# A change to a kernel

A Trainium2 kernel in raw Bass. Each change is traced through the code before it is run; then its result is given, and at the end why.

## The inputs

From the reference program:

~~~python
D_MODEL = 1024
BATCH = 1
SEQ = 512
DEPTH = 1
CTX_LEN = 256
GRID_W = 64
FOURIER_W = 512
FOURIER_GROUPS = 8
RWKV_W = D_MODEL - FOURIER_W
HEAD = 64
N_HEADS = RWKV_W // HEAD
N_DIR = 2
DECAY_RANK = 64
ICLR_RANK = 64
GATE_RANK = 128
D_FF = 2816
RWKV_PROJ_W = 3 * RWKV_W + N_DIR * DECAY_RANK + N_DIR * ICLR_RANK + GATE_RANK
PROJ_W = FOURIER_W + RWKV_PROJ_W
NORM_EPS = 1e-6
GN_EPS = 64e-5
KK_EPS = 1e-12
N_HEADS_2 = 8
HEAD_DIM = 64
D_ATT = N_HEADS_2 * HEAD_DIM
WIN_ROWS_MAX = 8
WIN_COLS = 16
D_CONV = 512
CONV_WIDTH = 31
N_GROUPS = 4
EXPERTS_PER_GROUP = 8
N_EXPERTS = N_GROUPS * EXPERTS_PER_GROUP
TOP_K_IN_GROUP = 2
D_EXPERT = 512
MOE_BLOCK = 128
NEG_INF = -1e30
Q0 = 0
K0 = Q0 + D_ATT
V0 = K0 + D_ATT
GLU0 = V0 + D_ATT
GA0 = GLU0 + 2 * D_CONV
GB0 = GA0 + D_MODEL
D_IN = GB0 + D_MODEL
_drawn_inputs = setup_inputs
def setup_inputs(seed=0):
    out = dict(first_inputs(seed))
    for name, value in second_inputs(seed + 1).items():
        if name != "x":
            out[name + "_2"] = value
    return out
def setup_inputs(seed=0):
    import zlib
    import numpy as np
    out = dict(_drawn_inputs(seed))
    spreads = {}
    factors = {'ctx': 3.136,
     'c_ctx': 5.579,
     'norm1_g': 2.714,
     'norm2_g': 3.098,
     'decay_w2': 8.0,
     'iclr_a2': 5.759,
     'k_k': 8.0,
     'k_a': 5.389,
     'gn_g': 8.0,
     'gn_b': 8.0,
     'fourier_g': 4.579,
     'ffn_conv_b': 6.745,
     'ctx_2': 3.907,
     'b_mod_2': 6.845,
     'norm_mix_2': 8.0,
     'rpb_2': 8.0,
     'conv_b_2': 8.0,
     'conv_ln_g_2': 8.0,
     'conv_ln_b_2': 8.0,
     'norm_ffn_2': 4.977,
     'b_router_group_2': 8.0,
     'b_router_expert_2': 8.0,
     'final_norm_2': 2.832}
    for name, (base, spread) in spreads.items():
        noise = np.random.default_rng([zlib.crc32(name.encode()), seed]).standard_normal(out[name].shape)
        drawn = base * np.exp(spread * noise) if base else spread * noise
        out[name] = jnp.asarray(drawn.astype(out[name].dtype))
    for name, factor in factors.items():
        out[name] = (out[name] * factor).astype(out[name].dtype)
    return out
~~~

## The kernel

This version passes the check below. Parts that the changes do not touch are left out, as marked.

~~~python
import numpy as np
import concourse.bass as bass
import concourse.mybir as mybir
from concourse.alu_op_type import AluOpType as ALU
ACT = mybir.ActivationFunctionType
F32 = mybir.dt.float32
I32 = mybir.dt.int32
U32 = mybir.dt.uint32
AX = mybir.AxisListType.X
ADD, SUB, MUL, MAX = ALU.add, ALU.subtract, ALU.mult, ALU.max
P = 128
D, KD = 1024, 8
SEQ, CTX = 512, 256
ALL = CTX + SEQ
GRID_W, ROWS = 64, SEQ // 64
CH, KC = 512, 4
HEAD = 64
CHUNK = 64
N_CTX, N_CHUNK = CTX // CHUNK, ALL // CHUNK
# ... lines 20 to 34 left out
BLOCK, SPAN = 16, 32
WINDOW, BIAS_OF = (0, 8, 24, 32), (0, 1, 1, 2)
def columns(fields):
    at, out = 0, {}
# ... lines 39 to 42 left out
FIELDS = [
# ... lines 44 to 46 left out
    ("b_mod", 48), ("norm_mix", 8), ("norm_ffn", 8),
    ("conv2_w", 31 * 4), ("conv2_b", 4), ("ln_g", 4), ("ln_b", 4), ("router_b", 36),
# ... lines 49 to 55 stand in the diff
def tiled(w, cols):
    k, m = w.shape
# ... lines 58 to 64 left out
def shape_constants():
    c = np.zeros((P, N_CONST), np.float32)
    p = np.arange(P)
    c[:, CAT["ident"]:][:, :128] = np.eye(P)
    c[:, CAT["ones"]:][:, :128] = 1
    c[:, CAT["head_ones"]:][:, :128] = p[:, None] // HEAD == p[None] // HEAD
# ... lines 71 to 79 stand in the diff
    c[:, CAT["upto"]:][:, :128] = (p[:, None] // CHUNK == p[None] // CHUNK) & (p[:, None] <= p[None])
    c[p, CAT["head_sum"] + 6 + p // HEAD] = 1
    for ct in range(4):
        c[:, CAT["head_spread"] + P * ct:][:, :P] = p[:, None] % 32 == 2 * ct + p[None] // HEAD
    c[:, CAT["before"]:][:, :128] = p[:, None] < p[None]
    for y in range(3):
        of, at = p[:, None] % BLOCK + (0, 16, 48)[y], np.arange(SPAN)[None] + (0, 8, 32)[y]
        start = np.clip(of - 8, 0, GRID_W - 16)
        c[:, CAT["window_neg"] + SPAN * y:][:, :SPAN] = np.where((at >= start) & (at < start + 16), 0, NEG)
    c[:, CAT["iota"]:][:, :P] = np.arange(P)[None]
    c[:, CAT["over_at"]:][:, :7] = SUBROWS * np.arange(1, 8)[None]
    c[:, CAT["turn_at"]:][:, :N_COLS + 1] = P * np.arange(N_COLS + 1)[None]
# ... lines 92 to 111 left out
def window_bias(rpb):
    q, row, col = np.arange(P)[:, None, None, None], np.arange(ROWS)[None, None, :, None], np.arange(SPAN)[None, None, None, :]
# ... lines 114 to 116 left out
def lay_out(i):
# ... lines 118 to 139 left out
    for name, a, b in (("cc1", "c", "c_ctx"), ("cc2", "c_2", "c_ctx_2")):
        both = np.stack([one[a][0], one[b]])
# ... lines 142 to 170 left out
class Core:
    def __init__(self, nc, d, out):
        self.nc, self.d, self.out = nc, d, out
        self.mem = nc.alloc_sbuf_tensor("mem", [P, 53100], F32)
        self.psum = nc.alloc_psum_tensor("psum", [P, 4096], F32)
        self.bank = [self.psum[:, 512 * i:512 * i + 512] for i in range(8)]
        self.vec = self.mem[:, 0:N_COL]
        self.const = self.mem[:, N_COL:N_COL + N_CONST]
        at = N_COL + N_CONST
# ... lines 180 to 189 left out
        self.free_at = at
# ... lines 191 to 208 left out
    def c(self, name, i=0, n=128):
        return self.const[:, CAT[name] + i:CAT[name] + i + n]
    def at(self, words, n):
        assert self.free_at + words + n <= 53100, (self.free_at + words + n)
        return self.mem[:, self.free_at + words:self.free_at + words + n]
# ... lines 214 to 229 left out
    def send_weights(self, sp, upto=None):
# ... lines 231 to 259 left out
        last = pe.matmul(bank[g:g + 32, :], k.c("pick", 31 - j // 4, 32), x, start=j < 4, stop=j >= len(pieces) - 4, skip_group_check=True)
# ... lines 261 to 263 left out
        last = pe.matmul(bank[:, at + 16 * q:at + 16 * q + 8], rows[:, P * q:P * q + P], k.c("by_piece", 0, 8),
                         start=True, stop=True, skip_group_check=True)
# ... lines 266 to 281 left out
class Applied:
    def __init__(self, k, name, src, dst, parts, gain, shift, after=None):
        self.src, self.dst, self.parts, self.gain, self.shift, self.after = src, dst, parts, gain, shift, after
        self.done = k.sem(name + "_applied")
    def apply(self, act):
        for kt in range(KD):
            if self.after:
                act.wait_ge(self.after, kt + 1)
            for i, (a, n) in enumerate(self.parts):
                act.activation(self.dst[:, kt, a:a + n], self.src[:, kt, a:a + n], ACT.Identity, bias=self.shift(kt, i),
                               scale=self.gain(kt, i)).then_inc(self.done, 1)
# ... lines 293 to 374 left out
            dve.tensor_scalar(mod[:, 8:16], mod[:, 8:16], 1.0, None, ADD).then_inc(s["scale"], 1)
# ... lines 376 to 382 left out
    def __init__(self, k, name, work, stat, spread, tiles=KD, second=None, stat2=None):
# ... lines 384 to 387 left out
        self.root, self.inverse = k.at(work + 1024 * n, P), k.at(work + 1024 * n + P, P)
# ... lines 389 to 394 left out
        ins = act.activation(halved(out) if len(src.shape) == 3 else out, src, ACT.Square)
# ... lines 396 to 400 left out
        for n, bank in enumerate((self.stat, self.stat2) if self.second else (self.stat,)):
# ... lines 402 to 503 left out
def factor_stage(k, A, R, K, B, r, kf, kk, vf, bonus_v, chunk_decay, wd, ad, lora, w0_rows, landed, store, r_dram, r_stored, temps):
    nc = k.nc
    W4 = ALL // 4
    ring = lambda at, n: k.mem[:, k.ring_at + at:k.ring_at + at + n]
    sig = ring(0, 6144).rearrange("p (t d c) -> p t d c", t=6, d=2)
    squares = ring(6144, 2 * ALL).rearrange("p (n w) -> p n w", n=2)
    root, inverse = ring(7680, W4), ring(7680 + W4, W4)
# ... lines 511 to 523 left out
    with nc.Block("factors") as block:
# ... lines 525 to 645 left out
        def _(dve):
            def bonus(ct):
                dve.wait_ge(s["bonus_mm"], 2 * ct + 2)
                dve.tensor_tensor(bonus_v[:, ct], k.bank[4 + ct][:, :], vf[:, ct, CTX:ALL], MUL).then_inc(s["bonus"], 1)
# ... lines 650 to 652 left out
            dve.memset(e_upto[0][:, :, 0], 1.0).then_inc(s["ones"], 1)
            dve.wait_ge(s["root"], 1)
            dve.reciprocal(inverse, root).then_inc(s["inverse"], 1)
            dve.memset(e_upto[1][:, :, 0], 1.0).then_inc(s["ones"], 1)
# ... lines 657 to 663 left out
            for u, (ct, d) in enumerate(units):
# ... lines 665 to 672 left out
                dve.wait_ge(s["scale"], u + 1)
# ... lines 674 to 685 left out
                dve.tensor_tensor(K[:, d, ct], t2, e_inv[u % 2], MUL).then_inc(s["k_done"], 1)
                dve.wait_ge(s["kk_a"], u + 1)
                dve.tensor_tensor(B[:, d, ct], B[:, d, ct], e_inv[u % 2], MUL).then_inc(s["b_done"], 1)
# ... lines 689 to 691 left out
def solve_blocks(eng, x, n, tmp, step, count):
    for j in range(31):
# ... lines 694 to 696 left out
        eng.tensor_tensor(part, x[:, 0:j + 1, j:j + 1].broadcast_to(shape),
                          n[:, j + 1:32, j:j + 1].rearrange("p i o -> p o i").broadcast_to(shape), MUL).then_inc(step, 1)
# ... lines 699 to 717 stand in the diff
    x_dram = nc.dram_tensor("scan_inverse", [N_CHUNK, 32, 1024], F32, kind="Internal").ap()
    batch = lambda x, b: x[4 * b:4 * b + 4].rearrange("n q c -> (n q) c")
    block = lambda x, c, h, b: x[c].rearrange("(q h b) (r c) -> h b r q c", h=2, b=2, r=32)[h, b]
    part = lambda h, b: slice(64 * h + 32 * b, 64 * h + 32 * b + 32)
# ... lines 722 to 729 stand in the diff
    over = lambda x, n=8: x.rearrange("p (q t) -> p q t", q=1).broadcast_to([x.shape[0], n, x.shape[1]])
    eye, eye_right = k.c("eye64", 0, 64), k.c("eye64", 32, 32)
    latent = lambda p: max(0, p - N_CTX)
    both = [(q, h) for q in range(8) for h in range(2)]
    piece = lambda x, q, h, p: x[heads[h], q // 4, q % 4, 64 * p:64 * p + 64]
    all_r = R.rearrange("p d c t -> p (d c t)")
    dft_tokens = all_r.rearrange("p (x t n) -> p x t n", x=2, t=4)
    dft_channels = ring(7680, 256)
# ... lines 738 to 743 stand in the diff
        @block_.sync
        def _(sp):
# ... lines 746 to 753 left out
            def inverse_out(b, src, step, n):
                sp.wait_ge(s[step], n)
                sp.dma_start(batch(x_dram, b), src).then_inc(s["x_out"], 16)
# ... lines 757 to 763 stand in the diff
                    for b in range(2):
                        sp.dma_start(X[part(h, b), c % 4, :, 32 * b:32 * b + 32], block(x_dram, c, h, b)).then_inc(s[f"x_in{c % 4}"], 16)
# ... lines 766 to 770 left out
            sp.wait_ge(s["v_mm"], 12)
# ... lines 772 to 775 left out
            sp.wait_ge(s["mixed"], KC)
            sp.dma_start(mixed_dram, before_y).then_inc(s["mixed_out"], 16)
            sp.wait_ge(s["tokens_mm"], KC)
            sp.dma_start(R, r_dram).then_inc(s["r_in"], 16)
# ... lines 780 to 784 left out
            for c in range(5, 8):
                inverse_in(c)
# ... lines 787 to 793 stand in the diff
            sp.wait_ge(s["loaded"], 16 * len(loads))
        @block_.gpsimd
        def _(pool):
            pool.memset(ring(4096, 2048), 0.0).then_inc(s["zeroed"], 1)
            pool.wait_ge(s["v_mm"], 12)
            pool.dma_start(dft_channels, k.d["chan_dft"]).then_inc(s["dft"], 16)
            pool.dma_start(before_y, uf_dram).then_inc(s["dft"], 16)
            pool.wait_ge(r_stored, 128)
            for x in range(2):
                pool.dma_start(all_r[:, 2048 * x:2048 * x + 2048], k.d["seq_dft"][x]).then_inc(s["tables"], 16)
            for b in (1, 2):
                if b == 1:
                    pool.wait_ge(s["v_mm"], 12)
                else:
                    pool.wait_ge(s["x_out"], 32)
                pool.memset(xb_p, 0.0).then_inc(s["zeroed"], 1)
                pool.wait_ge(s["zeroed"], b + 1)
# ... lines 811 to 814 left out
        def _(pe):
# ... lines 816 to 820 left out
            def columns_v(i):
                d, n = divmod(i, 6)
                bank = (G1, G2, G3, G4)[i % 4]
                if i >= 4:
                    pe.wait_ge(s[("v_even", "v_odd")[i % 2]], i // 2 - 1)
                if i == 6:
                    pe.wait_ge(s["vr"], 8)
                for c in range(2):
                    for ct in range(KC):
                        for h in range(2):
                            src = vf[:, ct] if d == 0 else vr[ct]
# ... lines 832 to 847 stand in the diff
                    pe.wait_ge(s["x"], p - 1 if p < 4 else p)
                for q, h in both:
# ... lines 850 to 864 stand in the diff
            def inverse(p, q, h, bank):
                last = pe.matmul(bank[heads[h], 256 + 32 * q:288 + 32 * q], TT[heads[h], q], E[heads[h], q], start=True, stop=True,
                                 skip_group_check=True)
                if (q, h) == both[-1]:
                    last.then_inc(s["q_mm"], 1)
            def whole_inverse(p, bank):
# ... lines 871 to 906 stand in the diff
                at = (3, 5)[ct % 2] * 512
                for t in range(4):
                    last = pe.matmul(k.psum[:, at + 256 * t:at + 256 * t + 256], uf[:, ct, P * t:P * t + P], dft_channels,
                                     start=True, stop=True, skip_group_check=True)
                last.then_inc(s["channels_mm"], 1)
            def tokens(ct):
                pe.wait_ge(s["channels"], ct + 1)
                pe.wait_ge(s["tables"], 32)
                if ct >= 2:
                    pe.wait_ge(s["mixed"], ct - 1)
# ... lines 917 to 919 left out
                last.then_inc(s["tokens_mm"], 1)
            first_banks = (GL, GU, GS, GY)
            for c in range(4):
                lower(c, first_banks[c])
            for i in range(12):
                columns_v(i)
                if i == 3:
                    for c in range(4, 8):
                        pe.wait_ge(s["n"], c - 3)
# ... lines 929 to 941 stand in the diff
            channels(2)
            tokens(1)
            channels(3)
            tokens(2)
            pe.wait_ge(s["mixed"], 2)
            corner(0, GL)
            tokens(3)
# ... lines 949 to 962 stand in the diff
            pe.wait_ge(s["n"], 10)
# ... lines 964 to 1011 stand in the diff
                if p == 0:
# ... lines 1013 to 1015 left out
                if p >= 2:
                    act.wait_ge(s["s_mm"], p - 1)
                if p >= N_CTX + 2:
                    act.wait_ge(s["y_mm"], latent(p) - 1)
                act.wait_ge(s["v_even"], 6)
                act.wait_ge(s["v_odd"], 6)
# ... lines 1022 to 1040 stand in the diff
            for i in range(0, 12, 2):
                act.wait_ge(s["v_mm"], i + 1)
                act.activation(columns_of_v(i), turned_v(i), ACT.Copy).then_inc(s["v_even"], 1)
            def take_channels(ct):
                act.wait_ge(s["channels_mm"], ct + 1)
                if ct >= 2:
                    act.wait_ge(s["tokens_mm"], ct - 1)
                at = (3, 5)[ct % 2] * 512
                act.activation(parts[ct % 2].rearrange("p t m -> p (t m)"), k.psum[:, at:at + 1024], ACT.Copy).then_inc(s["channels"], 1)
# ... lines 1050 to 1056 stand in the diff
            take_channels(2)
            take_mixed(1)
            take_channels(3)
            take_mixed(2)
# ... lines 1061 to 1078 stand in the diff
        def _(dve):
            def take_n(c, bank):
                dve.wait_ge(s["l_mm"], c + 1)
# ... lines 1082 to 1097 stand in the diff
            dve.memset(S, 0.0).then_inc(s["s"], 1)
            dve.tensor_copy(TT[:, :, 32:64], over(eye_right)).then_inc(s["tt"], 1)
            dve.memset(xb_d, 0.0).then_inc(s["s_sum"], 1)
            def take_v(i):
                dve.wait_ge(s["v_mm"], i + 1)
                dve.tensor_copy(columns_of_v(i), turned_v(i)).then_inc(s["v_odd"], 1)
# ... lines 1104 to 1110 left out
                take_v(i)
            dve.wait_ge(s["s_sum"], 1)
# ... lines 1113 to 1135 stand in the diff
                    dve.tensor_tensor(S, S, chunk_decay[:, p, :].rearrange("p (q t) -> p q t", t=1).broadcast_to([P, 8, 64]),
                                      MUL).then_inc(s["s"], 1)
                if p >= N_CTX:
                    dve.wait_ge(s["y_mm"], latent(p + 1))
                    if p == N_CTX:
                        dve.wait_ge(s["mixed_out"], 16)
                    for d in range(2):
                        c = p - N_CTX if d == 0 else N_CHUNK - 1 - p
                        y = Y[:, :, 64 * c:64 * c + 64]
                        new = GY[:, 256 * d:256 * d + 256].rearrange("p (c t) -> p c t", c=4)
                        new = new if d == 0 else new[:, :, ::-1]
# ... lines 1147 to 1156 stand in the diff
    squares = k.at(work + 2048, 4 * SEQ).rearrange("p (c t) -> p c t", c=4)
    root, inverse = k.at(work + 4096, P), k.at(work + 4096 + P, P)
    quarters = lambda x: x.rearrange("p (j w) -> p j w", j=4)
    s = {n: k.sem("rwkv_out_" + n) for n in ("mean_mm", "centred", "sq", "var_mm", "root", "inverse", "spread", "scaled", "based",
                                            "gate_mm", "done")}
    with nc.Block("rwkv_out") as block:
# ... lines 1163 to 1166 left out
        def _(pe):
            for ct in range(KC):
                pe.matmul(k.bank[ct][:, :], k.c("head_ones"), Y[:, ct], start=True, stop=True).then_inc(s["mean_mm"], 1)
# ... lines 1170 to 1182 left out
            pe.wait_ge(s["inverse"], 1)
# ... lines 1184 to 1190 left out
        def _(act):
# ... lines 1192 to 1199 left out
            act.activation(root, k.bank[0][:, 0:P], ACT.Sqrt, bias=k.v("eps_gn"), scale=1.0 / HEAD).then_inc(s["root"], 1)
# ... lines 1201 to 1203 left out
        def _(dve):
# ... lines 1205 to 1209 left out
            dve.reciprocal(inverse, root).then_inc(s["inverse"], 1)
# ... lines 1211 to 1224 left out
        self.banks, self.mod, self.rhs_ready, self.norm, self.before = [k.bank[b] for b in banks], mod, rhs_ready, norm, before
# ... lines 1226 to 1396 left out
        self.k, self.x, self.squares, self.bank = k, x, squares, bank
        self.root, self.inverse = k.at(work, 64), k.at(work + 64, 64)
# ... lines 1399 to 1428 left out
def ffn_stage(k, norm2, x1, gain, shift, h, hidden, work, down_args, mod_args, norm, context_args):
# ... lines 1430 to 1446 left out
    with nc.Block("ffn_up") as block:
# ... lines 1448 to 1513 left out
        def _(dve):
# ... lines 1515 to 1547 left out
            dve.tensor_scalar(total, norm.stat[:, 0:P], 1e-6 / D, 1e-12, MUL, ADD).then_inc(s["both"], 1)
            dve.wait_ge(s["both"], 1)
# ... lines 1550 to 1555 left out
def block_one(k):
# ... lines 1557 to 1568 left out
    rows, two = slice(0, P), [(d, slice(HEAD * d, HEAD * d + HEAD)) for d in range(2)]
# ... lines 1570 to 1578 left out
    vf, kf, r = three(22528, 4, ALL), three(35584, 4, ALL), three(38656, 4, SEQ)
# ... lines 1580 to 1587 left out
    A, R, K, B = four(0, ALL), four(6144, SEQ), four(10240, ALL), four(16384, ALL)
    bonus_v, Y, kk = three(25600, 4, SEQ), three(27648, 4, SEQ), three(25600, 4, ALL)
    chunk_decay = k.mem[:, k.decay_at:k.decay_at + 96].rearrange("p (n q) -> p n q", q=8)
    uf_dram = nc.dram_tensor("fourier_in", [P, 4 * SEQ], F32, kind="Internal").ap()
    r_dram = nc.dram_tensor("scan_r", [P, 2, KC, SEQ], F32, kind="Internal").ap()
    mixed_dram = nc.dram_tensor("fourier_out", [P, 4 * SEQ], F32, kind="Internal").ap()
    r_stored = k.sem("scan_r_stored")
    temps = (k.at(28672, 780), k.at(34048, 2 * ALL), k.at(31744, ALL), k.at(30208, ALL), k.at(40704, SEQ))
    factor_stage(k, A, R, K, B, r, kf, kk, vf, bonus_v, chunk_decay, wd, ad, lora, w0_rows, landed, (uf_dram, k.at(6144, 2048)), r_dram, r_stored, temps)
    context_of = lambda at: three(at, 8, ALL)[:, :, 0:CTX]
    x_low, x_high, mixed_at = context_of(0), context_of(10240), context_of(16384)
    x = lambda m: (x_low, x_high)[m // 4][:, 2 * (m % 4):2 * (m % 4) + 2]
    mixed = lambda ct: mixed_at[:, 2 * ct:2 * ct + 2]
# ... lines 1601 to 1607 stand in the diff
    rwkv_out_stage(k, Y, bonus_v, gd, g2, cat[:, 4:8], mixed, 30208, fourier_norm)
    x1, h2 = three(30208, KD, SEQ), three(35840, KD, SEQ)
    k.frees_later([k.number("w_out", g) for g in range(4)], "w_out_summed", 2)
    norm2, gains2 = Norm(k, "norm2", 22528, k.bank[4], k.bank[6]), k.small[:, 16:24]
    w_out_stage(k, cat, mixed, lambda m: m1[:, 16 + m, 0:1], x, x1, fourier_norm, norm2, gains2)
    hidden = three(0, KF, SEQ)
    x2 = three(17408, KD, SEQ)
    def down(m):
        out = []
        for half in range(2):
            g = k.number("w_down", 2 * m + half)
            w = k.slot(g, 11 * P).rearrange("p (k m) -> p k m", k=11)
            out.append((g, [(w[:, i], 11 * half + i) for i in range(11)]))
# ... lines 1621 to 1633 left out
        ins = pool.tensor_tensor(b, b, neg, ADD)
    ins.then_inc(done, 1)
def in_proj2_stage(k, x2, context, x, h, q, kf, v_tok, v_win, upad, sig, gate_a, gate_b, conv, bias0):
# ... lines 1637 to 1651 left out
    with nc.Block("in_proj2") as block:
        @block.sync
        def _(sp):
# ... lines 1655 to 1658 left out
            for b in range(4):
                for row in range(ROWS):
                    a, to = 64 * (row % 2) + WINDOW[b], SPAN * (row % 4)
# ... lines 1662 to 1695 left out
        def _(act):
            for kt in range(KD):
                act.wait_ge(s["normal"], kt + 1)
                act.activation(h[:, kt, CTX:ALL], h[:, kt, CTX:ALL], ACT.Identity, bias=shift[:, kt, 0:1],
                               scale=gain_f[:, kt:kt + 1]).then_inc(s["applied"], 1)
            for kt in range(KD):
                act.activation(h[:, kt, 0:CTX], context[:, kt], ACT.Identity, bias=shift[:, kt, 1:2],
                               scale=gain[:, kt, 1:2]).then_inc(s["applied"], 1)
            for i, (g, kind, t) in enumerate(units):
# ... lines 1705 to 1712 left out
                elif kind == "v":
                    half = g - k.number("w_in2_v", 0)
# ... lines 1715 to 1746 left out
def attention_stage(k, q, kf, v_ctx, v_win, att, biases, sums, work_p, work_t):
# ... lines 1748 to 1753 left out
    total, inverse = (sums[:, a:a + 16].rearrange("p (n u) -> p n u", n=2) for a in (8, 24))
    s = {n: k.sem("att_" + n) for n in ("masked", "s_mm", "biased", "neg", "exp", "turned", "pt", "av_mm", "inverse", "spread", "divisor", "out")}
    landed = [k.sem(f"att_bias_landed_{i}") for i in range(2)]
    heads = (slice(0, 64), slice(64, 128))
    scores_of = lambda u: k.psum[:, 1024 * (u % 2):1024 * (u % 2) + 1024].rearrange("p (h w) -> p h w", h=2)
    with nc.Block("attention") as block:
# ... lines 1760 to 1773 left out
        def _(pe):
            def scores(u):
# ... lines 1776 to 1778 left out
                for part in range(2):
                    for h in range(2):
                        r = heads[h]
                        keys = grid(kf[r, pair, CTX:ALL])[:, :, WINDOW[b]:WINDOW[b] + SPAN] if part == 0 else kf[r, pair, 0:CTX]
# ... lines 1783 to 1969 left out
def route_stage(k, x, spread, gain, shift, experts, h, weights, table, h_dram, w_router, work, at_rows, gather, gate, gate_row):
# ... lines 1971 to 1993 left out
    X, chosen = (spare[:, a:a + 256].rearrange("p (i a n) -> p i a n", i=2, a=4) for a in (3072, 3328))
# ... lines 1995 to 2007 left out
    with nc.Block("route") as block:
# ... lines 2009 to 2021 left out
        def _(pe):
# ... lines 2023 to 2029 left out
            for kt in range(KD):
                apply.ready(pe, kt, 0)
                half = slice(64 * (kt % 2), 64 * (kt % 2) + 64)
# ... lines 2033 to 2091 left out
            def over(x, n):
                return x.broadcast_to([P, 4, n])
# ... lines 2094 to 2140 left out
            step(dve.tensor_tensor_scan(upto, k.c("ones", 0, 33), chain, 0.0, MUL, ADD))
# ... lines 2142 to 2167 left out
                dve.tensor_scalar(diagonal[:, kt], k.c("ident"), gate(kt), None, MUL).then_inc(s["diagonal"], 1)
# ... lines 2169 to 2198 left out
        self.last = [k.sem(f"moe_last_landed_{i}") for i in range(2)]
# ... lines 2200 to 2263 left out
    def both_experts(pe, bank, name, n, xs, tiles, cols=slice(0, 512)):
        pair = [experts.weights(name, n, h) for h in range(2)]
# ... lines 2266 to 2291 left out
        for half in range(2):
# ... lines 2293 to 2298 left out
        pair = [experts.weights("w_downe", n, h)[0] for h in range(2)]
# ... lines 2300 to 2352 left out
            def over(o):
                n = N_TURN + o
                sp.wait_ge(down_mm, n)
                for h in range(2):
                    e = sp.value_load(k.over_i[0:1, 2 * o + h:2 * o + h + 1], min_val=0, max_val=N_EXP - 1)
                    for i, name in enumerate(("w_gate", "w_upe", "w_downe")):
                        experts.load(sp, name, e, 2 * i + h)
# ... lines 2360 to 2369 left out
            def over(o):
                gather(pool, N_TURN + o)
                scatter(pool, N_TURN + o)
                pool.wait_ge(stored[o % 2], 8 * N_TURN + 16 * (o // 2 + 1))
# ... lines 2374 to 2385 left out
            def over(o):
                n = N_TURN + o
                turn_x(pe, n)
                gate_up(pe, n)
                turn_hidden(pe, n)
                down(pe, n)
# ... lines 2392 to 2397 left out
            def over(o):
                act_part(act, N_TURN + o)
                act_silu(act, N_TURN + o)
# ... lines 2401 to 2409 left out
            def over(o):
                n = N_TURN + o
                dve_hidden(dve, n)
                dve_turned(dve, n)
                dve_rows(dve, n)
# ... lines 2415 to 2419 left out
    total, root, inverse = (k.small[:, a:a + 4] for a in (0, 4, 8))
    s = {n: k.sem("combine_" + n) for n in ("first", "both", "square", "root", "inverse", "out", "stored")}
    landed = [k.sem(f"combine_landed_{tt}") for tt in range(4)]
    eight = lambda x: x.rearrange("p (k n) -> p k n", k=KD)
# ... lines 2424 to 2449 left out
                dve.scalar_tensor_tensor(out=a, in0=b, scalar=weights[:, tt, 1:2], in1=a, op0=MUL, op1=ADD).then_inc(s["both"], 1)
# ... lines 2451 to 2544 left out
~~~

## The check

Each version is built for the chip and then run in the instruction-level simulator with its race detector on. The run must end, and the outputs must be finite and agree with the reference within bounds. A version can fail by a data race, a semaphore race, a deadlock, NaN or inf, wrong values, a read of memory that it has not written, or a refusal by the build. The simulator fills memory that was never written with NaN and refuses most reads of bytes that still belong to an earlier tile. The race detector takes semaphore waits and drains, with what follows from them, as order. Queue order serves between TensorE's matmuls and transposes, except in the row-tile case below; on another engine it does not order a compute instruction's write after an earlier compute instruction's read, whatever the distance. It also counts as data races, when nothing orders them, two engines on one PSUM bank and 32-partition quadrant, reads included; two matmuls from different row tiles of one tiling mode into one bank and quadrant; and two Pool instructions in which different Q7 cores both read or both write the same 16 partitions, the cores being counted from each operand's start partition. A wait on an engine's compute instruction covers its earlier compute instructions. Most reads of SBUF or PSUM bytes last written under another tensor's name are refused, padding included.

## Change 1, to the kernel above

~~~diff
--- before.py
+++ after.py
@@ -49,7 +49,7 @@
     ("eps_norm", 1), ("eps_gn", 1), ("eps_kk", 1), ("zero", 1), ("cc1", 16), ("cc2", 16),
 ]
 COL, N_COL = columns(FIELDS)
-CONSTS = [("ident", 128), ("ones", 128), ("head_ones", 128), ("eye64", 64), ("scan_l", 64), ("scan_f", 128), ("scan_r", 64), ("by_row", 2),
+CONSTS = [("ident", 128), ("ones", 128), ("head_ones", 128), ("eye64", 64), ("scan_l", 64), ("scan_a", 128), ("scan_r", 64), ("by_row", 2),
           ("upto", 128), ("head_sum", 38), ("head_spread", 4 * 128), ("before", 128), ("window_neg", 3 * 32),
           ("iota", 128), ("over_at", 7), ("turn_at", N_COLS + 1), ("slot_value", 16), ("pick", 63), ("by_piece", 8), ("quarter", 4 * 128)]
 CAT, N_CONST = columns(CONSTS)
@@ -71,9 +71,7 @@
     s, t = p[:, None] % CHUNK, np.arange(CHUNK)[None]
     c[:, CAT["eye64"]:][:, :64] = s == t
     c[:, CAT["scan_l"]:][:, :64] = -1.0 * (t < s)
-    c[:, CAT["scan_f"]:][:, :128] = 1
-    for h in range(2):
-        c[HEAD * h:HEAD * h + HEAD, CAT["scan_f"] + HEAD * h:][:, :HEAD] = (t < s)[:HEAD]
+    c[:, CAT["scan_a"]:][:, :128] = np.tile(t > s, 2)
     c[:, CAT["scan_r"]:][:, :64] = s <= t
     for t2 in range(2):
         c[t2::32, CAT["by_row"] + t2] = 1
@@ -699,19 +697,22 @@
         eng.wait_ge(step, count + 2 * j + 1)
         last = eng.tensor_tensor(x[:, 0:j + 1, j + 1:32], x[:, 0:j + 1, j + 1:32], part, ADD).then_inc(step, 1)
     return last
-def scan_stage(k, A, R, K, B, vf, Y, chunk_decay, work, after_v, before_y, r_dram, r_stored, uf_dram, mixed_dram, loads):
+def scan_stage(k, A, R, K, B, vf, Y, chunk_decay, work, after_v, before_y, r_at, r_dram, r_stored, uf_dram, mixed_dram, loads):
     nc = k.nc
     ring = lambda at, n: k.mem[:, k.ring_at + at:k.ring_at + at + n]
     pair = lambda x, n: x.rearrange("p (q c) -> p q c", q=n)
     blocks = lambda x: x.rearrange("p (r c) -> p r c", r=32)
     N = ring(0, 4096).rearrange("p (n q c) -> p n q c", n=8, q=8)
     X = ring(4096, 2048).rearrange("p (n q c) -> p n q c", n=4, q=8)
-    F, TT, E, tmp_d = pair(ring(6144, 1024), 8), pair(ring(7168, 512), 8), pair(ring(7680, 256), 8), ring(7936, 256)
+    Mka, Z, TT, E, tmp_d = pair(ring(6144, 512), 8), pair(ring(6656, 512), 8), pair(ring(7168, 512), 8), pair(ring(7680, 256), 8), ring(7936, 256)
     V = work[:, 0:6144].rearrange("p (d n c) -> p d n c", d=2, n=N_CHUNK)
     nb_d, xb_d, nb_p, xb_p = (work[:, 6144 + 1024 * i:6144 + 1024 * (i + 1)] for i in range(4))
     S, tmp_p = pair(work[:, 10240:10752], 8), work[:, 10752:11008]
     two = lambda x: x.rearrange("p (h q c) -> p h q c", h=2, q=8)
-    KB, W, Mr = (two(after_v[:, 1024 * i:1024 * (i + 1)]) for i in range(3))
+    grouped = lambda x: x.rearrange("p (i g c) -> p i g c", i=2, g=8)
+    KB = [grouped(after_v[:, 1024 * i:1024 * i + 1024]) for i in range(2)]
+    Mr = [grouped(after_v[:, 2048:3072]), grouped(work[:, 0:1024])]
+    of = lambda x, q, h: x[:, q // 4, 4 * h + q % 4]
     UV = [two(nb_d), two(xb_d)]
     vr = [x[:, 768 * i:768 * i + 768] for x in (before_y, work[:, 8192:10240]) for i in range(2)]
     n_dram = nc.dram_tensor("scan_lower", [N_CHUNK, 32, 1024], F32, kind="Internal").ap()
@@ -722,8 +723,8 @@
     GL, G1, G2, G3, G4, GU, GS, GY = k.bank
     s = {n: k.sem("scan_" + n) for n in (
         "l_mm", "n", "n_out0", "n_out1", "n_out2", "blocks0", "blocks1", "blocks2", "step_d", "step_p", "x_out",
-        "x_in0", "x_in1", "x_in2", "x_in3", "zeroed", "vr", "v_mm", "v_even", "v_odd", "f_mm", "f", "tt", "e_mm", "e", "q_mm", "x",
-        "dft", "tables", "channels_mm", "channels", "tokens_mm", "mixed", "mixed_out", "r_in", "loaded", "w_mm", "w", "kb_mm", "kb", "mr_mm", "mr", "uv", "u_v", "u_mm", "u0", "u1", "s_mm", "s_sum", "s", "y_mm", "y")}
+        "x_in0", "x_in1", "x_in2", "x_in3", "zeroed", "vr", "v_mm", "v_even", "v_odd", "tt", "e_mm", "e", "q_mm", "x",
+        "dft", "tables", "channels_mm", "channels", "tokens_mm", "mixed", "mixed_out", "r_in", "loaded", "ka_mm", "ka", "kr_mm", "kb", "mr", "uv", "mv_mm", "z_mm", "z0", "z1", "u_mm", "u0", "u1", "s_mm", "s_sum", "s", "y_mm", "y")}
     heads = (slice(0, 64), slice(64, 128))
     col = lambda q, n=64: slice(n * q, n * q + n)
     eight = lambda x: x.rearrange("p (q t) -> p q t", q=8)
@@ -738,6 +739,9 @@
     uf = before_y.rearrange("p (c t) -> p c t", c=KC)
     token_banks = (GY, GL, GY, GU)
     parts = [after_v[:, 1024 + 1024 * i:2048 + 1024 * i].rearrange("p (t m) -> p t m", t=4) for i in range(2)]
+    eye_at = N_COL + CAT["eye64"]
+    eye_and = lambda h, at: k.mem[heads[h], eye_at:2 * at - eye_at].rearrange("p (x d) -> p x d", x=2)[:, :, 0:64]
+    half = lambda i, x: k.psum[:, 512 + 1024 * i:1536 + 1024 * i].rearrange("p (g x t) -> p g x t", g=8, x=2)[:, :, x]
     columns_of_v = lambda i: V[:, i // 6, 2 * (i % 6):2 * (i % 6) + 2]
     turned_v = lambda i: (G1, G2, G3, G4)[i % 4][:, :].rearrange("p (n c) -> p n c", n=2)
     with nc.Block("scan") as block_:
@@ -757,7 +761,7 @@
                 sp.wait_ge(s["x_out"], 16 * (b + 1))
             def inverse_in(c):
                 if c >= 4:
-                    sp.wait_ge(s["w_mm"], c - 3)
+                    sp.wait_ge(s["u_mm"], c - 3)
                 else:
                     sp.wait_ge(s["zeroed"], 1)
                 for h in range(2):
@@ -787,7 +791,7 @@
             inverse_out(2, xb_p, "step_p", 126)
             for c in range(8, 12):
                 inverse_in(c)
-            sp.wait_ge(s["kb_mm"], N_CTX + 1)
+            sp.wait_ge(s["kr_mm"], 2 * N_CTX + 1)
             sp.wait_ge(s["mixed_out"], 16)
             for to, src in loads:
                 sp.dma_start(to, src).then_inc(s["loaded"], 16)
@@ -832,16 +836,28 @@
                             last = pe.matmul(bank[heads[1 - h], col(4 * c + ct)], src[heads[h], 64 * (2 * n + c):64 * (2 * n + c) + 64],
                                              eye[heads[h]], start=True, stop=True, skip_group_check=True)
                 last.then_inc(s["v_mm"], 1)
-            def turned_a(p, q, h):
-                at = 128 * (q % 4) + 64 * h
-                pe.matmul((G1, G2)[q // 4][heads[1 - h], at:at + 64], piece(A, q, h, p), eye[heads[h]], start=True, stop=True,
-                          skip_group_check=True)
-            def keys_of_a(p, q, h):
-                at = 128 * (q % 4) + 64 * (1 - h)
-                last = pe.matmul((G1, G2)[q // 4][heads[1 - h], at:at + 64], piece(A, q, h, p), piece(K, q, h, p), start=True, stop=True,
-                                 skip_group_check=True)
-                if q % 4 == 3 and h == 1:
-                    last.then_inc(s["f_mm"], 1)
+            def own_keys(p, beside=None):
+                if p == 0:
+                    pe.wait_ge(s["kb"], 1)
+                elif p == 1:
+                    pe.wait_ge(s["ka"], 1)
+                else:
+                    pe.wait_ge(s["kb"], 2 * p - 1)
+                    if p > N_CTX:
+                        pe.wait_ge(s["mr"], 2 * latent(p - 1) + 1)
+                if beside is not None:
+                    inverse_ready(beside)
+                for q, h in both:
+                    last = pe.matmul(G1[heads[1 - h], col(q)], piece(K, q, h, p), piece(A, q, h, p), start=True, stop=True,
+                                     skip_group_check=True)
+                    if beside is not None:
+                        inverse(beside, q, h, GL)
+                last.then_inc(s["ka_mm"], 1)
+            def from_v(p, q, h):
+                last = pe.matmul(GU[heads[1 - h], col(q)], Mka[heads[1 - h], q], V[heads[1 - h], q // 4, p, col(q % 4)], start=q == 0,
+                                 stop=False, skip_group_check=True)
+                if (q, h) == both[-1]:
+                    last.then_inc(s["mv_mm"], 1)
             def corner(p, bank):
                 pe.wait_ge(s[f"x_in{p % 4}"], 64 * (p // 4 + 1))
                 if p >= 2:
@@ -850,15 +866,26 @@
                     last = pe.matmul(bank[heads[h], 32 * q:32 * q + 32], N[part(h, 1), p % 8, q], X[part(h, 1), p % 4, q, 32:64],
                                      start=True, stop=True, skip_group_check=True)
                 last.then_inc(s["e_mm"], 1)
-            def columns_kb(p):
-                if p == 1:
+            def keys(p, i):
+                if p:
+                    pe.wait_ge(s["kb"], 2 * p + i - 1)
+                    if i == 0:
+                        pe.wait_ge(s["ka"], p + 1)
+                if p > N_CTX:
+                    pe.wait_ge(s["mr"], 2 * latent(p) + i - 1)
+                if p == 1 and i == 1:
                     pe.wait_ge(s["n"], N_CHUNK)
-                for q, h in both:
-                    bank = (G3, G4)[h]
-                    pe.matmul(bank[heads[h], col(q)], piece(B, q, h, p), eye[heads[h]], start=True, stop=True, skip_group_check=True)
-                    last = pe.matmul(bank[heads[1 - h], col(q)], piece(K, q, h, p), eye[heads[h]], start=True, stop=True,
-                                     skip_group_check=True)
-                last.then_inc(s["kb_mm"], 1)
+                if p == N_CTX and i == 0:
+                    pe.wait_ge(s["r_in"], 16)
+                n = 128 if p >= N_CTX else 64
+                for q in range(4 * i, 4 * i + 4):
+                    for h in range(2):
+                        bank, at = k.bank[1 + 2 * i + h], 128 * (q % 4)
+                        columns = eye_and(h, r_at + SEQ * q + 64 * latent(p)) if p >= N_CTX else eye[heads[h]]
+                        pe.matmul(bank[heads[h], at:at + n], piece(B, q, h, p), columns, start=True, stop=True, skip_group_check=True)
+                        last = pe.matmul(bank[heads[1 - h], at:at + n], piece(K, q, h, p), columns, start=True, stop=True,
+                                         skip_group_check=True)
+                last.then_inc(s["kr_mm"], 1)
             def inverse_ready(p):
                 pe.wait_ge(s["tt"], p + 2)
                 pe.wait_ge(s["e"], p + 1)
@@ -871,36 +898,6 @@
                 inverse_ready(p)
                 for q, h in both:
                     inverse(p, q, h, bank)
-            def state_factors(p):
-                pe.wait_ge(s["f"], 2 * (p + 1))
-                pe.wait_ge(s["x"], p + 1)
-                for q, h in both:
-                    for to in range(2):
-                        last = pe.matmul((G1, G2)[h][heads[to], col(q)], F[heads[1 - h], q, heads[to]], X[heads[1 - h], p % 4, q],
-                                         start=True, stop=True, skip_group_check=True)
-                last.then_inc(s["w_mm"], 1)
-            def u_of_v(p, beside=None):
-                if beside is not None:
-                    inverse_ready(beside)
-                pe.wait_ge(s["w"], p + 1)
-                pe.wait_ge(s["uv"], p + 1)
-                if p:
-                    pe.wait_ge(s["u0"], p)
-                    pe.wait_ge(s["u1"], p)
-                for q, h in both:
-                    last = pe.matmul(GU[heads[h], col(q)], W[heads[1 - h], h, q], UV[p % 2][heads[1 - h], h, q], start=q == 0, stop=False,
-                                     skip_group_check=True)
-                    if beside is not None:
-                        inverse(beside, q, h, GL)
-                last.then_inc(s["u_v"], 1)
-            def read(p):
-                pe.wait_ge(s["kb"], p + 1)
-                for q, h in both:
-                    bank = (G3, G4)[h]
-                    r = R[heads[h], q // 4, q % 4, 64 * latent(p):64 * latent(p) + 64]
-                    pe.matmul(bank[heads[h], col(q)], piece(B, q, h, p), r, start=True, stop=True, skip_group_check=True)
-                    last = pe.matmul(bank[heads[1 - h], col(q)], piece(K, q, h, p), r, start=True, stop=True, skip_group_check=True)
-                last.then_inc(s["mr_mm"], 1)
             def channels(ct):
                 if ct >= 2:
                     pe.wait_ge(s["channels"], ct - 1)
@@ -929,13 +926,12 @@
                         lower(c, first_banks[c - 4])
             pe.wait_ge(s["v_even"], 6)
             pe.wait_ge(s["v_odd"], 6)
-            for q, h in both:
-                turned_a(0, q, h)
-                keys_of_a(0, q, h)
-            columns_kb(0)
+            keys(0, 0)
+            keys(0, 1)
+            own_keys(0)
             pe.wait_ge(s["dft"], 32)
             pe.wait_ge(s["n"], 8)
-            pe.wait_ge(s["kb"], 1)
+            pe.wait_ge(s["kb"], 2)
             channels(0)
             channels(1)
             tokens(0)
@@ -949,14 +945,16 @@
             whole_inverse(0, GL)
             corner(1, GS)
             lower(8, G3)
-            state_factors(0)
             whole_inverse(1, GS)
             corner(2, GL)
             lower(9, G4)
             pe.wait_ge(s["mixed"], KC)
-            u_of_v(0)
+            pe.wait_ge(s["ka"], 1)
+            for q, h in both:
+                from_v(0, q, h)
             whole_inverse(2, GL)
             corner(3, GS)
+            own_keys(1)
             pe.wait_ge(s["n"], 9)
             lower(10, G3)
             whole_inverse(3, GS)
@@ -964,48 +962,51 @@
             lower(11, G4)
             for p in range(N_CHUNK):
                 more = p + 1 < N_CHUNK
+                ahead = p + 2 if 2 <= p < N_CHUNK - 2 else None
                 pe.wait_ge(s["s"], p + 1)
-                pe.wait_ge(s["u_v"], p + 1)
-                for q, h in both:
-                    last = pe.matmul(GU[heads[h], col(q)], W[heads[h], h, q], S[heads[h], q], start=False, stop=True,
-                                     skip_group_check=True)
-                    if more:
-                        turned_a(p + 1, q, h)
-                last.then_inc(s["u_mm"], 1)
                 if p > N_CTX:
                     pe.wait_ge(s["y"], latent(p))
                 for q, h in both:
+                    last = pe.matmul(GU[heads[1 - h], col(q)], piece(A, q, h, p), S[heads[h], q], start=False, stop=True,
+                                     skip_group_check=True)
+                    if (q, h) == both[-1]:
+                        last.then_inc(s["z_mm"], 1)
                     if p >= N_CTX:
                         pe.matmul(GY[heads[h], col(q)], S[heads[h], q], R[heads[h], q // 4, q % 4, 64 * latent(p):64 * latent(p) + 64],
                                   start=q == 0, stop=False, skip_group_check=True)
+                if more:
+                    keys(p + 1, 0)
+                pe.wait_ge(s["z0"], p + 1)
+                pe.wait_ge(s["z1"], p + 1)
+                pe.wait_ge(s["x"], max(4, p + 1))
+                for q, h in both:
+                    last = pe.matmul(GS[heads[h], col(q)], X[heads[1 - h], p % 4, q], Z[heads[1 - h], q], start=True, stop=True,
+                                     skip_group_check=True)
+                    if (q, h) == both[-1]:
+                        last.then_inc(s["u_mm"], 1)
                     if more:
-                        keys_of_a(p + 1, q, h)
-                ahead = p + 2 if 2 <= p < N_CHUNK - 2 else None
+                        from_v(p + 1, q, h)
+                if more:
+                    keys(p + 1, 1)
                 if ahead:
                     corner(ahead, GL)
                 pe.wait_ge(s["u0"], p + 1)
                 pe.wait_ge(s["u1"], p + 1)
+                pe.wait_ge(s["uv"], p + 1)
                 if more:
-                    if p == 0:
-                        pe.wait_ge(s["x"], 4)
+                    pe.wait_ge(s["kb"], 2 * p + 2)
                     for q, h in both:
-                        last = pe.matmul(GS[heads[h], col(q)], KB[:, h, q], UV[p % 2][:, h, q], start=True, stop=True,
+                        last = pe.matmul(GS[heads[h], col(q)], of(KB[p % 2], q, h), UV[p % 2][:, h, q], start=True, stop=True,
                                          skip_group_check=True)
                     last.then_inc(s["s_mm"], 1)
                 if p >= N_CTX:
                     pe.wait_ge(s["mr"], 2 * latent(p + 1))
                     for q, h in both:
-                        last = pe.matmul(GY[heads[h], col(q)], UV[p % 2][:, h, q], Mr[:, h, q], start=False, stop=True,
+                        last = pe.matmul(GY[heads[h], col(q)], UV[p % 2][:, h, q], of(Mr[p % 2], q, h), start=False, stop=True,
                                          skip_group_check=True)
                     last.then_inc(s["y_mm"], 1)
-                if more:
-                    columns_kb(p + 1)
-                    state_factors(p + 1)
-                    if p + 1 == N_CTX:
-                        pe.wait_ge(s["r_in"], 16)
-                    if p + 1 >= N_CTX:
-                        read(p + 1)
-                    u_of_v(p + 1, ahead)
+                if p + 2 < N_CHUNK:
+                    own_keys(p + 2, ahead)
         @block_.scalar
         def _(act):
             def copy_v(p):
@@ -1022,19 +1023,14 @@
                 for h in range(2):
                     ins = act.activation(UV[p % 2][heads[1 - h], h].rearrange("p (d q) c -> p d (q c)", d=2), V[heads[1 - h], :, p], ACT.Copy)
                 ins.then_inc(s["uv"], 1)
-            def take_kb(p):
-                act.wait_ge(s["kb_mm"], p + 1)
-                for h in range(2):
-                    ins = act.activation(KB[:, h], eight((G3, G4)[h][:, :]), ACT.Copy)
-                ins.then_inc(s["kb"], 1)
+            def take_kb(p, i):
+                act.wait_ge(s["kr_mm"], 2 * p + i + 1)
+                if p >= 2:
+                    act.wait_ge(s["s_mm"], p - 1)
+                act.activation(KB[p % 2][:, i], half(i, 0), ACT.Copy).then_inc(s["kb"], 1)
             def take_x(p, bank):
                 act.wait_ge(s["q_mm"], p + 1)
                 act.activation(X[:, p % 4, :, 32:64], eight(bank[:, 256:512]), ACT.Copy).then_inc(s["x"], 1)
-            def take_w(p):
-                act.wait_ge(s["w_mm"], p + 1)
-                for h in range(2):
-                    ins = act.activation(W[:, h], eight((G1, G2)[h][:, :]), ACT.Copy)
-                ins.then_inc(s["w"], 1)
             for ct in range(KC):
                 for a, n in ((0, CTX), (CTX, SEQ)):
                     act.activation(vr[ct][:, a:a + n], vf[:, ct, a:a + n][:, ::-1], ACT.Copy).then_inc(s["vr"], 1)
@@ -1050,7 +1046,8 @@
             def take_mixed(ct):
                 act.wait_ge(s["tokens_mm"], ct + 1)
                 act.activation(uf[:, ct], token_banks[ct][:, :], ACT.Copy).then_inc(s["mixed"], 1)
-            take_kb(0)
+            take_kb(0, 0)
+            take_kb(0, 1)
             take_channels(0)
             take_channels(1)
             take_mixed(0)
@@ -1061,18 +1058,20 @@
             copy_v(0)
             take_mixed(3)
             take_x(0, GL)
-            take_w(0)
             take_x(1, GS)
             take_x(2, GL)
             take_x(3, GS)
             for p in range(N_CHUNK):
                 more = p + 1 < N_CHUNK
+                act.wait_ge(s["z_mm"], p + 1)
+                act.activation(Z[heads[0]], eight(GU[heads[0], :]), ACT.Copy).then_inc(s["z0"], 1)
+                if more:
+                    take_kb(p + 1, 0)
                 act.wait_ge(s["u_mm"], p + 1)
-                act.activation(UV[p % 2][heads[0], 0], eight(GU[heads[0], :]), ACT.Copy, scale=-1.0).then_inc(s["u0"], 1)
+                act.activation(UV[p % 2][heads[0], 0], eight(GS[heads[0], :]), ACT.Copy, scale=-1.0).then_inc(s["u0"], 1)
                 if more:
+                    take_kb(p + 1, 1)
                     copy_v(p + 1)
-                    take_kb(p + 1)
-                    take_w(p + 1)
                     if 2 <= p < N_CHUNK - 2:
                         take_x(p + 2, GL)
         @block_.vector
@@ -1082,16 +1081,25 @@
                 if c >= 8:
                     dve.wait_ge(s["e_mm"], c - 7)
                 dve.tensor_tensor(N[:, c % 8], eight(bank[:, :]), over(k.c("scan_l", 0, 64)), MUL).then_inc(s["n"], 1)
-            def take_f(p):
-                for i, bank in enumerate((G1, G2)):
-                    dve.wait_ge(s["f_mm"], 2 * p + i + 1)
-                    dve.tensor_tensor(F[:, 4 * i:4 * i + 4], bank[:, :].rearrange("p (q t) -> p q t", q=4),
-                                      over(k.c("scan_f", 0, 128), 4), MUL).then_inc(s["f"], 1)
-            def take_corner(p, bank):
+            def take_ka(p):
+                dve.wait_ge(s["ka_mm"], p + 1)
+                if p:
+                    dve.wait_ge(s["mv_mm"], p)
+                dve.tensor_tensor(Mka, eight(G1[:, :]), over(k.c("scan_a", 0, 64)), MUL).then_inc(s["ka"], 1)
+            def take_mr(p, i):
+                dve.wait_ge(s["kr_mm"], 2 * p + i + 1)
+                if p >= N_CTX + 2:
+                    dve.wait_ge(s["y_mm"], latent(p) - 1)
+                if p == N_CTX + 1:
+                    dve.wait_ge(s["mv_mm"], N_CTX)
+                    dve.wait_ge(s["uv"], N_CTX)
+                dve.tensor_tensor(Mr[p % 2][:, i], half(i, 1), over(k.c("scan_r", 0, 64)), MUL).then_inc(s["mr"], 1)
+            def turn_corner(p):
                 dve.wait_ge(s[f"x_in{p % 4}"], 64 * (p // 4 + 1))
                 if p:
                     dve.wait_ge(s["q_mm"], p)
                 dve.transpose(TT[:, :, 0:32], X[:, p % 4, :, 0:32]).then_inc(s["tt"], 1)
+            def take_corner(p, bank):
                 dve.wait_ge(s["e_mm"], p + 1)
                 dve.tensor_tensor(E, eight(bank[:, 0:256]), over(eye_right), ADD).then_inc(s["e"], 1)
             first_banks = (GL, GU, GS, GY)
@@ -1113,23 +1121,36 @@
             dve.memset(xb_d[:, 0:1024:33], 1.0).then_inc(s["step_d"], 1)
             dve.wait_ge(s["blocks0"], 16)
             solve_blocks(dve, blocks(xb_d), blocks(nb_d), tmp_d, s["step_d"], 1)
-            take_f(0)
+            take_ka(0)
+            turn_corner(0)
             take_corner(0, GL)
+            turn_corner(1)
             take_corner(1, GS)
             take_n(8, G3)
+            turn_corner(2)
             take_corner(2, GL)
             take_n(9, G4)
+            turn_corner(3)
             take_corner(3, GS)
+            take_ka(1)
             take_n(10, G3)
             take_n(11, G4)
             for p in range(N_CHUNK):
                 more = p + 1 < N_CHUNK
+                ahead = 2 <= p < N_CHUNK - 2
+                dve.wait_ge(s["z_mm"], p + 1)
+                dve.tensor_copy(Z[heads[1]], eight(GU[heads[1], :])).then_inc(s["z1"], 1)
+                if more and p + 1 >= N_CTX:
+                    take_mr(p + 1, 0)
+                if ahead:
+                    turn_corner(p + 2)
                 dve.wait_ge(s["u_mm"], p + 1)
-                dve.tensor_scalar(UV[p % 2][heads[1], 1], eight(GU[heads[1], :]), -1.0, None, MUL).then_inc(s["u1"], 1)
+                dve.tensor_scalar(UV[p % 2][heads[1], 1], eight(GS[heads[1], :]), -1.0, None, MUL).then_inc(s["u1"], 1)
+                if more and p + 1 >= N_CTX:
+                    take_mr(p + 1, 1)
+                if ahead:
+                    take_corner(p + 2, GL)
                 if more:
-                    take_f(p + 1)
-                    if 2 <= p < N_CHUNK - 2:
-                        take_corner(p + 2, GL)
                     dve.wait_ge(s["s_mm"], p + 1)
                     dve.tensor_tensor(S, S, eight(GS[:, :]), ADD).then_inc(s["s_sum"], 1)
                     dve.wait_ge(s["s_sum"], p + 2)
@@ -1147,10 +1168,8 @@
                         first = p < N_CTX + (N_CHUNK - N_CTX) // 2
                         ins = dve.tensor_copy(y, new) if first else dve.tensor_tensor(y, y, new, ADD)
                     ins.then_inc(s["y"], 1)
-                if more and p + 1 >= N_CTX:
-                    dve.wait_ge(s["mr_mm"], latent(p + 2))
-                    for h in range(2):
-                        dve.tensor_tensor(Mr[:, h], eight((G3, G4)[h][:, :]), over(k.c("scan_r", 0, 64)), MUL).then_inc(s["mr"], 1)
+                if p + 2 < N_CHUNK:
+                    take_ka(p + 2)
 def rwkv_out_stage(k, Y, bonus_v, gate_in, g2, rw, mixed, work, norm):
     nc = k.nc
     centred = k.at(work, 4 * SEQ).rearrange("p (c t) -> p c t", c=4)
@@ -1601,7 +1620,7 @@
     cat, g2 = three(6144, 8, SEQ), k.at(38400, CH)
     loads = [(x(m), halved(d["x0"][:, m, CTX:ALL])) for m in range(KD)]
     loads += [(mixed_at, mixed_dram.rearrange("p (i w) -> p i w", i=8)), (g2, d["gate_g2"])]
-    scan_stage(k, A, R, K, B, vf, Y, chunk_decay, k.at(30208, 11008), k.at(22528, 3072), k.at(27648, 2048), r_dram, r_stored,
+    scan_stage(k, A, R, K, B, vf, Y, chunk_decay, k.at(30208, 11008), k.at(22528, 3072), k.at(27648, 2048), k.free_at + 6144, r_dram, r_stored,
                uf_dram, mixed_dram, loads)
     k.retire()
     fourier_norm = Norm(k, "fourier_norm", 23808, k.bank[1], k.bank[5], tiles=KC)
~~~

### Trace

1. Hunks, in order.
- `scan_f` becomes `scan_a`, same width 128, filled with `np.tile(t > s, 2)`.
- `scan_stage` gains `r_at`. `F` is split into `Mka` and `Z` (ring 6144..7168). `KB` and `Mr` become pairs of buffers; `Mr[1]` lies on `work[0:1024]`, which is part of V.
- Semaphores `f*`, `w*`, `kb_mm`, `mr_mm`, `u_v` go. `ka_mm`, `ka`, `kr_mm`, `mv_mm`, `z_mm`, `z0`, `z1` come.
- `eye_and` and `half` are added.
- SP waits move to `u_mm` and `kr_mm`.
- PE: `own_keys` (G1), `from_v` (GU), `keys` (banks 1-2 or 3-4), and a reordered loop.
- ACT: `take_kb(p, i)` and a Z copy. `take_w` is gone.
- DVE: `take_ka`, `take_mr`, `turn_corner` split from `take_corner`, and a Z copy.
- The caller passes `k.free_at + 6144`.

2. Mask and shapes. `own_keys` forms K^T A, with key time on the partition and A's time on the column. `t > s` keeps earlier keys, and [128,64] tiled twice gives [128,128]. `from_v` contracts over `heads[1 - h]` and lands in GU[heads[1-h]], where `piece(A...)` times S also lands. The algebra is consistent.

3. `eye_and`: the span from `eye_at` to `2 * at - eye_at` halves into blocks starting at `eye_at` and `at`. The work area ends at free_at + 41216 <= 53100, so free_at <= 11884. The largest `at` is free_at + 6144 + 3584 + 448 = free_at + 10176, so the slice ends below 44120. The access is [64, 2, 64], partition in dim 0, inside `mem`. R at `SEQ * q` matches its (d c t) layout, and line 1604 puts R at 6144. Legal.

4. `keys` puts q, h into bank 1+2i+h at 128*(q%4). `half` indexes g = 4h + q%4 over two banks, and `of` reads the same index. B fills heads[h] and K heads[1-h], as UV expects. This agrees.

5. Does removing `wait u_v` leave two row tiles unordered in GU? `from_v` uses row tile heads[1-h] into GU[heads[1-h]], while the z matmul uses row tile heads[h] into it.
- For p+1, z waits s >= p+2. That DVE product follows a wait on s_mm >= p+1, issued after `from_v(p+1)`, so it covers it.
- For p = 0, `from_v(0)` precedes `corner(3)`. DVE waits e_mm >= 4, and `whole_inverse(3)` waits e >= 4.
- In reverse, `from_v(p+1)` comes after `wait z0` and `wait z1`.
All three are ordered.

6. Is G1 safe between `own_keys` and `keys`? kb counts are (0,0)=1, (0,1)=2, (1,0)=3, (1,1)=4.
- own_keys(0) waits kb >= 1. own_keys(1) waits ka >= 1. keys(1,0) waits kb >= 1 and ka >= 2.
- own_keys(2) waits kb >= 3, which is take_kb(1,0).
- own_keys(6) waits kb >= 11 and mr >= 2*latent(5)+1 = 3, which is take_mr(5,0).
- keys(5,0) waits kb >= 9, mr >= 1, ka >= 6.
The PE overwrites only what both readers have finished, and the row tiles are separated by the same waits.

7. Mka: take_ka(p) waits mv_mm >= p before overwriting. `from_v(p+1)` is behind ka >= p+2 in keys(p+1,0), or ka >= 2 at p = 0. `Mr[1]` over V: take_mr(5) waits mv_mm >= 4 and uv >= 4, so the last readers of chunks 0..3 are done.

8. Deadlock? At p = 0 PE needs s, z0, z1, x >= 4, u0, u1, uv and kb >= 2, all made from earlier PE results. keys(1,1) needs n >= 12, and DVE reaches take_n(11) before its loop, after take_ka(1), whose own_keys(1) PE issues first. At p = 2, ahead = 4: X chunk 4 needs u_mm >= 1. DVE's early turn_corner(4) needs q_mm >= 4, from whole_inverse(3). At p = 3, keys(4,0) needs r_in, which follows tokens_mm = 4. No cycle appears in the printed lines.

9. SP loads wait kr_mm >= 9, which is keys(4,0). That is issued after z(3), own_keys(3) and keys(3,1), the last readers of context columns of A, K and B. Closed.

10. Now the two readers of one keys bank. After keys(4,0), in iteration p = 3, banks 1 and 2 hold B/K transposes in x = 0 and the R products in x = 1, interleaved every 64 words.
- ACT runs `take_kb(4, 0)`: `act.wait_ge(s["kr_mm"], 2 * p + i + 1)` is 9, s_mm >= 3, then it reads `half(0, 0)`: banks 1 and 2, all 128 partitions.
- DVE runs `take_mr(4, 0)`: kr_mm >= 9 again. The y_mm wait needs p >= 6, and the mv_mm/uv waits need p == 5. It then reads `half(0, 1)`: the same banks 1 and 2, all 128 partitions.
Does anything order the pair? DVE waits nowhere on `kb`, and ACT waits nowhere on `mr`. ACT's preceding instruction is the Z[heads[0]] copy, DVE's the Z[heads[1]] copy, both released by z_mm >= 4. PE's waits on kb and mr come only later, at own_keys(5) or keys(5,0). So the two reads are released by one increment and are concurrent.

11. Do disjoint columns rescue it? The Trainium skill's PSUM page says ScalarE and VectorE on the same bank and 32-partition quadrant raise a collision even for reads on disjoint columns. The check counts reads too. In the replaced code the R products were written by `read(p)` only after `kb`, so DVE's read of G3/G4 followed ACT's; that order is gone.

12. The same pair recurs for (4,1) on banks 3 and 4 after kr_mm >= 10, and for every later p up to 11. By contrast, Z and U are split by `heads[0]`/`heads[1]`, which are different quadrants, and take_ka reads G1 only after own_keys has waited for kb and mr.

13. Weighing: values, space and progress look sound. The unordered ACT and DVE reads of banks 1-2 at chunk 4 hold on every schedule, since no semaphore path joins them. The forecast is a PSUM bank conflict, reported as a data race.

Verdict before the run: it fails with a data race (chance of passing: 4 in 100).

### Result

The version failed with a data race.

~~~text
PsumBankConflict: PSUM bank conflict (core 0): Activation READ(psum) and the earlier DVE READ(psum) both use PSUM bank 1, partitions 0-31, and nothing orders them: the earlier instruction is DVE instruction #379 and engine Activation is only synchronized with DVE instructions through #377.
Prior Instruction I-5148 : DVE TensorTensor wait:S[scan_kr_mm]>=9 out=[dt.float32@mem_set+36371:[[53100, 128], [1, 512]]] in=[dt.float32@psum_set+576:[[4096, 128], [128, 8], [1, 64]], dt.float32@mem_set+1492:[[53100, 128], [0, 8], [1, 64]]] op=AluOpType.mult  update:S[scan_mr]++1
Current Instruction I-4771 : ACT Activation wait:S[scan_s_mm]>=3 out=[dt.float32@mem_set+34323:[[53100, 128], [1, 512]]] in=[dt.float32@psum_set+512:[[4096, 128], [128, 8], [1, 64]], 0, 1, 0] func=ActivationFunctionType.Copy  update:S[scan_kb]++1
~~~

## Trying a fix

Step 10 found it. DVE's wait `scan_kr_mm` >= 9 and its `psum_set+576` operand are `take_mr(4, 0)`; ACT's wait `scan_s_mm` >= 3 and `psum_set+512` are `take_kb(4, 0)`. A repair must order these reads, so `take_mr` waits for the matching `kb`, for both halves and every later chunk.

~~~diff
--- before.py
+++ after.py
@@ -1089,4 +1089,5 @@
             def take_mr(p, i):
                 dve.wait_ge(s["kr_mm"], 2 * p + i + 1)
+                dve.wait_ge(s["kb"], 2 * p + i + 1)
                 if p >= N_CTX + 2:
                     dve.wait_ge(s["y_mm"], latent(p) - 1)
~~~

`take_kb(p, i)` makes `kb` exactly 2p + i + 1, so each DVE read now follows ACT's read of the same banks. The next `keys` already waits for both readers. No cycle forms: `take_kb` needs only `kr_mm` and an older `s_mm`, and ACT reaches it without the matching `mr`. The remaining risk is a second fault hidden behind this one, in the reused buffers or in left-out lines; the visible orderings look closed. Chance of passing: 85 in 100.

The patched version passed the check.

The run confirms that the one added wait removes the conflict and that no other fault shows in the check; the patched version was not run on a chip. The patch cures the fault by real order: DVE's read starts after ACT's read of the same banks has completed. It gives up the overlap of those two reads, and DVE's later instructions also queue behind the wait. The `kr_mm` wait kept beside it is redundant, since ACT already waited for it.

## Why change 1 failed

The deciding rule is per PSUM bank and 32-partition quadrant, reads included, so the alternating 64-word blocks do not separate the two readers. The check applies that rule, and the Trainium skill's PSUM page states it for the chip.

In the passing kernel `read(p)` began with `pe.wait_ge(s["kb"], p + 1)` and DVE waited on `mr_mm`, so ACT had finished before DVE read.

By that skill page, overlapping ScalarE and VectorE reads raise `PSUM_COLLISION` and mostly return wrong data. Chip behaviour of this version: not run.

The trace in hindsight. The forecast was right. Step 10 decided it, with step 11 supplying the rule. Step 3 has a false attribution, "line 1604 puts R at 6144": that line is the `scan_stage` call, and R is placed by `A, R, K, B = four(0, ALL), four(6144, SEQ)`. The offset and the bound 44120 recount correctly. The other counts recount too: kb >= 11 and mr >= 3 for `own_keys(6)`, kb >= 9 and ka >= 6 for `keys(5, 0)`. The pass of the patched version agrees with the closures of steps 5 to 9 in the simulator. Step 8 was limited to the printed lines, and its "all made from earlier PE results" is false for `s`: `s` >= 1 comes from `dve.memset(S, 0.0)`, which does not change its conclusion.

To carry over. When a change merges two products into one PSUM bank and lets ScalarE and VectorE each take their own columns, check that a wait or a chain of waits orders the two reads wherever they share a 32-partition quadrant, since a shared matmul semaphore releases both and disjoint columns do not help.
